# Permuted-group attention scores regrouped into a per-head hi/lo layout with paired matmuls, first-layer square sums moved earlier, and scheduler cost constants adjusted

A Trainium2 kernel in Tile, reviewed for correctness before it was run.

## The reference

~~~python
import math
import jax, jax.numpy as jnp
from jax import lax
import numpy as np
D_MODEL = 1024
BATCH = 1
SEQ = 512
DEPTH = 2
D_RNN = D_MODEL
N_LRU_BLOCKS = 8
LRU_BLOCK = D_RNN // N_LRU_BLOCKS
RNN_CONV_WIDTH = 4
LRU_C = 8.0
HEAD_DIM = 128
HEADS_PER_GROUP = 4
DILATED_GROUPS = ((128, 1), (512, 4), (2048, 16))
N_GROUPS = len(DILATED_GROUPS)
N_ATT_HEADS = N_GROUPS * HEADS_PER_GROUP
ATT_WIDTH = N_ATT_HEADS * HEAD_DIM
ATT_OUT_WIDTH = HEADS_PER_GROUP * HEAD_DIM
BLOCK = 128
ROPE_THETA = 10000.0
D_FF = 3 * D_MODEL
FFN_CONV_WIDTH = 3
EPS = 1e-6
NEG_INF = -1e30
IN_SPLITS = (D_RNN, D_RNN, ATT_WIDTH, ATT_WIDTH, ATT_WIDTH, D_MODEL, D_MODEL)
N_IN = sum(IN_SPLITS)
kernel_name = "hybrid_rglru_dilated_attn_convffn"
def rms_norm(x, g):
    x32 = x.astype(jnp.float32)
    y = x32 * lax.rsqrt(jnp.mean(x32 * x32, axis=-1, keepdims=True) + EPS)
    return (y * g.astype(jnp.float32)).astype(x.dtype)
def causal_depthwise_conv(x, w, b):
    width = w.shape[0]
    s = x.shape[1]
    xp = jnp.pad(x, ((0, 0), (width - 1, 0), (0, 0)))
    out = b
    for i in range(width):
        out = out + xp[:, i:i + s] * w[i]
    return out
def block_diag_linear(x, w, b):
    bsz, s, c = x.shape
    nb = w.shape[0]
    y = jnp.einsum('bsni,nij->bsnj', x.reshape(bsz, s, nb, c // nb), w)
    return y.reshape(bsz, s, c) + b
def rg_lru(x, wa, ba, wx, bx, lam):
    r = jax.nn.sigmoid(block_diag_linear(x, wa, ba).astype(jnp.float32))
    i = jax.nn.sigmoid(block_diag_linear(x, wx, bx).astype(jnp.float32))
    log_a = -LRU_C * r * jax.nn.softplus(-lam.astype(jnp.float32))
    a = jnp.exp(log_a)
    mult = jnp.sqrt(-jnp.expm1(2.0 * log_a))
    u = mult * (i * x.astype(jnp.float32))
    def combine(left, right):
        a_l, b_l = left
        a_r, b_r = right
        return a_l * a_r, a_r * b_l + b_r
    _, h = lax.associative_scan(combine, (a, u), axis=1)
    return h.astype(x.dtype)
def rotary(x, positions):
    half = x.shape[-1] // 2
    inv_freq = ROPE_THETA ** (-jnp.arange(half, dtype=jnp.float32) / half)
    ang = positions.astype(jnp.float32)[..., None] * inv_freq
    cos = jnp.cos(ang)[:, :, None, :]
    sin = jnp.sin(ang)[:, :, None, :]
    x32 = x.astype(jnp.float32)
    x1, x2 = x32[..., :half], x32[..., half:]
    return jnp.concatenate([x1 * cos - x2 * sin, x2 * cos + x1 * sin], axis=-1).astype(x.dtype)
def dilated_window_attention(q, k, v, dilation, span):
    bsz, s, h, dh = q.shape
    n = s // dilation
    nb = -(-n // BLOCK)
    n_pad = nb * BLOCK
    def to_blocks(t):
        t = t.reshape(bsz, n, dilation, h, dh).transpose(0, 2, 1, 3, 4)
        t = jnp.pad(t, ((0, 0), (0, 0), (0, n_pad - n), (0, 0), (0, 0)))
        return t.reshape(bsz, dilation, nb, BLOCK, h, dh)
    def with_prev(t):
        prev = jnp.pad(t, ((0, 0), (0, 0), (1, 0), (0, 0), (0, 0), (0, 0)))[:, :, :-1]
        return jnp.concatenate([prev, t], axis=3)
    qb = to_blocks(q)
    kw = with_prev(to_blocks(k))
    vw = with_prev(to_blocks(v))
    scores = jnp.einsum('bgnqhd,bgnkhd->bgnhqk', qb, kw).astype(jnp.float32)
    qi = jnp.arange(BLOCK)[:, None]
    kj = jnp.arange(2 * BLOCK)[None, :]
    dist = qi + BLOCK - kj
    blk = jnp.arange(nb)[:, None, None]
    valid = (dist >= 0)[None] & (dist <= span)[None] & ((blk > 0) | (kj >= BLOCK)[None])
    scores = jnp.where(valid[None, None, :, None], scores, NEG_INF)
    m = jnp.max(scores, axis=-1, keepdims=True)
    p = jnp.exp(scores - m)
    den = jnp.sum(p, axis=-1, keepdims=True)
    out = jnp.einsum('bgnhqk,bgnkhd->bgnqhd', (p / den).astype(v.dtype), vw)
    lse = (m + jnp.log(den))[..., 0].transpose(0, 1, 2, 4, 3)
    out = out.reshape(bsz, dilation, n_pad, h, dh)[:, :, :n].transpose(0, 2, 1, 3, 4).reshape(bsz, s, h, dh)
    lse = lse.reshape(bsz, dilation, n_pad, h)[:, :, :n].transpose(0, 2, 1, 3).reshape(bsz, s, h)
    return out, lse
def dilated_attention_mixer(q, k, v, positions, q_g, k_g):
    bsz, s, _ = q.shape
    q = q.reshape(bsz, s, N_ATT_HEADS, HEAD_DIM)
    k = k.reshape(bsz, s, N_ATT_HEADS, HEAD_DIM)
    v = v.reshape(bsz, s, N_ATT_HEADS, HEAD_DIM)
    q = rotary(rms_norm(q, q_g), positions) * (HEAD_DIM ** -0.5)
    k = rotary(rms_norm(k, k_g), positions)
    outs, lses = [], []
    for gi, (window, dilation) in enumerate(DILATED_GROUPS):
        hs = slice(gi * HEADS_PER_GROUP, (gi + 1) * HEADS_PER_GROUP)
        o, l = dilated_window_attention(q[:, :, hs], k[:, :, hs], v[:, :, hs], dilation, window // dilation)
        outs.append(o)
        lses.append(l)
    wts = jax.nn.softmax(jnp.stack(lses, axis=0), axis=0)
    o = jnp.sum(wts[..., None] * jnp.stack(outs, axis=0).astype(jnp.float32), axis=0)
    return o.reshape(bsz, s, ATT_OUT_WIDTH).astype(q.dtype)
def setup_inputs(seed: int = 0) -> dict:
    key = jax.random.key(seed)
    ks = jax.random.split(key, 24)
    f32 = jnp.float32
    def nrm(k, shape, scale):
        return jax.random.normal(k, shape, f32) * scale
    x = jax.random.normal(ks[0], (BATCH, SEQ, D_MODEL), f32)
    offsets = jax.random.randint(ks[1], (BATCH, 1), 0, 1024, dtype=jnp.int32)
    positions = offsets + jnp.arange(SEQ, dtype=jnp.int32)[None, :]
    a_pow = jax.random.uniform(ks[2], (DEPTH, D_RNN), f32, 0.9, 0.999)
    a0 = a_pow ** (1.0 / LRU_C)
    lru_lambda = jnp.log(a0) - jnp.log1p(-a0)
    return {
        "x": x,
        "positions": positions,
        "ln1_g": 1.0 + nrm(ks[3], (DEPTH, D_MODEL), 0.02),
        "w_in": nrm(ks[4], (DEPTH, D_MODEL, N_IN), D_MODEL ** -0.5),
        "rnn_conv_w": nrm(ks[5], (DEPTH, RNN_CONV_WIDTH, D_RNN), RNN_CONV_WIDTH ** -0.5),
        "rnn_conv_b": nrm(ks[6], (DEPTH, D_RNN), 0.01),
        "lru_wa": nrm(ks[7], (DEPTH, N_LRU_BLOCKS, LRU_BLOCK, LRU_BLOCK), LRU_BLOCK ** -0.5),
        "lru_ba": nrm(ks[8], (DEPTH, D_RNN), 0.01),
        "lru_wx": nrm(ks[9], (DEPTH, N_LRU_BLOCKS, LRU_BLOCK, LRU_BLOCK), LRU_BLOCK ** -0.5),
        "lru_bx": nrm(ks[10], (DEPTH, D_RNN), 0.01),
        "lru_lambda": lru_lambda,
        "q_norm_g": 1.0 + nrm(ks[11], (DEPTH, N_ATT_HEADS, HEAD_DIM), 0.02),
        "k_norm_g": 1.0 + nrm(ks[12], (DEPTH, N_ATT_HEADS, HEAD_DIM), 0.02),
        "proj_rnn": nrm(ks[13], (DEPTH, D_RNN, D_MODEL), D_RNN ** -0.5),
        "proj_attn": nrm(ks[14], (DEPTH, ATT_OUT_WIDTH, D_MODEL), ATT_OUT_WIDTH ** -0.5),
        "w_out": nrm(ks[15], (DEPTH, D_MODEL, D_MODEL), D_MODEL ** -0.5),
        "ln2_g": 1.0 + nrm(ks[16], (DEPTH, D_MODEL), 0.02),
        "w_up": nrm(ks[17], (DEPTH, D_MODEL, 2 * D_FF), D_MODEL ** -0.5),
        "ffn_conv_w": nrm(ks[18], (DEPTH, FFN_CONV_WIDTH, 2 * D_FF), FFN_CONV_WIDTH ** -0.5),
        "ffn_conv_b": nrm(ks[19], (DEPTH, 2 * D_FF), 0.01),
        "w_down": nrm(ks[20], (DEPTH, D_FF, D_MODEL), D_FF ** -0.5),
    }
def reference(x, positions, ln1_g, w_in, rnn_conv_w, rnn_conv_b, lru_wa, lru_ba, lru_wx, lru_bx,
              lru_lambda, q_norm_g, k_norm_g, proj_rnn, proj_attn, w_out, ln2_g, w_up,
              ffn_conv_w, ffn_conv_b, w_down):
    cuts = np.cumsum(IN_SPLITS)[:-1].tolist()
    for l in range(DEPTH):
        h = rms_norm(x, ln1_g[l])
        z = h @ w_in[l]
        xr, gr, q, k, v, g_rnn, g_att = jnp.split(z, cuts, axis=-1)
        xr = causal_depthwise_conv(xr, rnn_conv_w[l], rnn_conv_b[l])
        hr = rg_lru(xr, lru_wa[l], lru_ba[l], lru_wx[l], lru_bx[l], lru_lambda[l])
        y_rnn = hr * jax.nn.gelu(gr)
        y_att = dilated_attention_mixer(q, k, v, positions, q_norm_g[l], k_norm_g[l])
        merged = jax.nn.sigmoid(g_rnn) * (y_rnn @ proj_rnn[l]) + jax.nn.sigmoid(g_att) * (y_att @ proj_attn[l])
        x = x + merged @ w_out[l]
        h2 = rms_norm(x, ln2_g[l])
        u = causal_depthwise_conv(h2 @ w_up[l], ffn_conv_w[l], ffn_conv_b[l])
        u_gate, u_val = jnp.split(u, 2, axis=-1)
        x = x + (jax.nn.gelu(u_gate) * u_val) @ w_down[l]
    return x
_drawn_inputs = setup_inputs
def setup_inputs(seed=0):
    import zlib
    import numpy as np
    out = dict(_drawn_inputs(seed))
    spreads = {}
    factors = {'ln1_g': 5.515,
     'lru_ba': 21.874,
     'lru_bx': 8.0,
     'q_norm_g': 8.0,
     'k_norm_g': 8.0,
     'ffn_conv_b': 27.728,
     'ln2_g': 8.0,
     'rnn_conv_b': 2.839}
    for name, (base, spread) in spreads.items():
        noise = np.random.default_rng([zlib.crc32(name.encode()), seed]).standard_normal(out[name].shape)
        drawn = base * np.exp(spread * noise) if base else spread * noise
        out[name] = __import__('jax').numpy.asarray(drawn.astype(out[name].dtype))
    for name, factor in factors.items():
        out[name] = (out[name] * factor).astype(out[name].dtype)
    return out
~~~

## The kernel before

This version passed the check below.

Parts that the change does not touch are left out, as marked.

~~~python
import numpy as np
import concourse.bass as bass
import concourse.tile as tile
from concourse import mybir
F32 = mybir.dt.float32
F32R = mybir.dt.float32r
I32 = mybir.dt.int32
AF = mybir.ActivationFunctionType
ALU = mybir.AluOpType
AX = mybir.AxisListType
PSUM = bass.MemoryType.PSUM
L, S, D, FF, NH = 2, 512, 1024, 3072, 12
EPS = 1e-6
BIG = 1e30
NQ = 12
NS = 21
LOOK = 2
RAW = 2
BACK = 1500.0
BACK_END = 600.0
MARGIN = 1500.0
HOP = 6500.0
AT = 2
DEBUG = 0
# ... lines 25 to 29 left out
QK_GROUPS = {
# ... lines 31 to 33 left out
V_GROUPS = {
# ... lines 35 to 37 left out
ATT_ORDER = ["N1", "P1", "v0", "va", "P2", "N2", "P3", "P4", "vb"]
IN_ORDER = ("N1", "N2", "v0")
# ... lines 40 to 66 left out
GROUPS = [(l,) + g for l in range(L) for g in layer_groups()]
NUNITS = sum(g[3] // 2 for g in GROUPS)
# ... lines 69 to 83 left out
def pack_params(w):
    out = np.empty((L, 128, P_N), np.float32)
    def put(at, a):
        n = a.shape[1] // 128
        out[:, :, at:at + n] = a.reshape(L, n, 128).transpose(0, 2, 1)
# ... lines 89 to 100 left out
def constants():
    c = np.zeros((128, C_N), np.float32)
    c[:, C_ID:C_ID + 128] = np.eye(128)
    q = np.arange(128)[:, None]
    k = np.arange(128)[None, :]
    big = np.float32(BIG)
    zero = np.float32(0)
    c[:, C_M0:C_M0 + 128] = np.where(k >= q, zero, big)
    c[:, C_M0 + 128:C_M0 + 256] = np.where(k <= q, zero, big)
    c[:, C_M1:C_M1 + 128] = np.where(k <= q, zero, big)
    c[:, C_M2:C_M2 + 128] = np.where((k <= q) & (k % 4 == q % 4), zero, big)
    c[:, C_FR:C_FR + 64] = (10000.0 ** (-np.arange(64, dtype=np.float32) / np.float32(64)).astype(np.float64)).astype(np.float32)[None, :]
    return c
def two_pi_parts():
    tp = 2 * np.pi
    parts = []
    for _ in range(3):
        m, e = np.frexp(tp)
        p = np.ldexp(np.floor(m * 256) / 256, e)
        parts.append(float(p))
        tp -= p
    return parts + [float(np.float32(tp))]
class Chain:
    def __init__(self, gen, prio):
        self.gen, self.prio, self.done, self.req, self.end = gen, prio, False, {}, 0.0
    def step(self):
        try:
            self.req = next(self.gen)
        except StopIteration:
            self.done = True
def need(eng, t=0.0, at=0, s=0, q=0, y=0, after=()):
    return {"eng": eng, "t": t, "at": at, "s": s, "q": q, "y": y, "after": after}
def trunk(tc, wst, lruw, xT, pos, par, gqk, cst, yT):
    from contextlib import ExitStack
    nc = tc.nc
    with ExitStack() as ctx:
        cp = ctx.enter_context(tc.tile_pool(name="cp", bufs=1))
        ring = ctx.enter_context(tc.tile_pool(name="ring", bufs=3))
        sm = ctx.enter_context(tc.tile_pool(name="sm", bufs=4))
        dr = ctx.enter_context(tc.tile_pool(name="dr", bufs=4, space=bass.MemoryType.DRAM))
        xh = [cp.tile([128, 512], F32, name=f"xh{c}") for c in range(8)]
        xl = [cp.tile([128, 512], F32, name=f"xl{c}") for c in range(8)]
        whis = [cp.tile([128, 1024], F32, name=f"whi{j}") for j in range(3)]
        wlos = [cp.tile([128, 1024], F32, name=f"wlo{j}") for j in range(3)]
        for i in range(NQ):
            cp.tile([128, 4, 512], F32, name="quad", tag=f"quad{i}", bufs=1)
        for i in range(NS):
            cp.tile([128, 512], F32, name="slot", tag=f"slot{i}", bufs=1)
        ps_acc = ctx.enter_context(tc.tile_pool(name="ps_acc", bufs=4, space=PSUM))
        ps_at = ctx.enter_context(tc.tile_pool(name="ps_at", bufs=AT, space=PSUM))
        ps_y = ctx.enter_context(tc.tile_pool(name="ps_y", bufs=2, space=PSUM))
        ctx.enter_context(tc.manual_schedule())
        T = {"pe": 0.0, "dve": 0.0, "act": 0.0, "table": ""}
        TABLE = {AF.Exp: "e", AF.Tanh: "e", AF.Sqrt: "s", AF.Gelu_apprx_tanh: "g", AF.Sin: "n"}
        def size(ap):
            n = 1
            for d in ap.shape[1:]:
                n *= d
            return n
        def on_dve(n, dep, fast=1.0):
            wait = 130.0 if dep >= T["dve"] - 1.0 else 0.0
            T["dve"] = max(T["dve"], dep) + wait + 66.0 + n * 1.05 / fast
            return T["dve"]
        def act(out, src, func, dep=0.0, **kw):
            table = TABLE.get(func, T["table"])
            extra = 1283.0 if table != T["table"] else 0.0
            T["table"] = table
            nc.scalar.activation(out, src, func, **kw)
            ap = 93.0 * ((not isinstance(kw.get("scale", 1.0), float)) + ("bias" in kw) + ("accum_out" in kw))
            T["act"] = max(T["act"], dep) + extra + ap + 93.0 + 0.834 * size(out)
            return T["act"]
        def copy(out, src, dep=0.0):
            nc.scalar.copy(out, src)
            T["act"] = max(T["act"], dep) + 93.0 + 0.834 * size(out)
            return T["act"]
        def tt(out, a, b, op, dep=0.0):
            nc.vector.tensor_tensor(out, a, b, op=op)
            return on_dve(size(out), dep)
        def stt(out, a, s, b, op0, op1, dep=0.0):
            nc.vector.scalar_tensor_tensor(out, a, s, b, op0=op0, op1=op1)
            return on_dve(size(out) + 60, dep)
        def ts(out, a, s1, s2, op0, op1=None, dep=0.0):
            if op1 is None:
                nc.vector.tensor_scalar(out, a, s1, None, op0=op0)
            else:
                nc.vector.tensor_scalar(out, a, s1, s2, op0=op0, op1=op1)
            return on_dve(size(out), dep, 1.6)
        def recip(out, a, dep=0.0):
            nc.vector.reciprocal(out, a)
            return on_dve(6 * size(out), dep)
        def on_pe(n, passes=1):
            T["pe"] += passes * max(109.0, n / 2.4 + 2.0)
        def rr(ap):
            return ap.bitcast(F32R)
        def mm3(ps, ah, al, bh, bl, first, last):
            nc.tensor.matmul(ps, rr(ah), rr(bh), start=first, stop=False)
            nc.tensor.matmul(ps, rr(ah), rr(bl), start=False, stop=False)
            nc.tensor.matmul(ps, rr(al), rr(bh), start=False, stop=last)
            on_pe(size(ps), 3)
        def transpose(out, src):
            nc.tensor.transpose(out, src, ident)
            on_pe(128)
        chains = []
        y_free = [2]
        at_free = [0.0] * AT
        serial = [0]
        def fits(c):
            r = c.req
            return (len(sslots) >= r["s"] and len(quads) >= r["q"] and y_free[0] >= r["y"]
                    and sum(f < 1e18 for f in at_free) >= r["at"] and all(d.done for d in r["after"]))
        def advance(c):
            e = c.req["eng"]
            c.step()
            c.end = T[e]
            if c.done:
                chains.remove(c)
        def start(gen, prio=None):
            if prio is None:
                serial[0] += 1
                prio = serial[0]
            c = Chain(gen, prio)
            c.step()
            if not c.done:
                chains.append(c)
                chains.sort(key=lambda c: c.prio)
            return c
        def ready(c, limit):
            r, now = c.req, T["pe"]
            if not fits(c):
                return False
            t = max([r["t"]] + [d.end for d in r["after"]])
            if r["eng"] == "pe":
                return t + MARGIN <= now and (r["at"] == 0 or sorted(at_free)[r["at"] - 1] + MARGIN <= now)
            e = T[r["eng"]]
            return e - now < limit and t <= max(e, now)
        def offer(limit):
            more = True
            while more:
                more = False
                for c in chains:
                    if ready(c, limit):
                        advance(c)
                        more = True
                        break
        def push(c):
            e = c.req["eng"]
            T[e] = max([T[e], c.req["t"]] + [d.end for d in c.req["after"]])
            advance(c)
        def force():
            for c in chains:
                if fits(c):
                    push(c)
                    return
            raise RuntimeError("no chain can go on: %d %d %d %s " % (len(sslots), len(quads), y_free[0], at_free) + str(
                [(c.gen.__qualname__, {k: v for k, v in c.req.items() if k != "after"}, [d.done for d in c.req["after"]]) for c in chains]))
        def ensure(c):
            while not c.done:
                if fits(c):
                    push(c)
                else:
                    force()
        def split(hi, lo, src, t=0.0, strided=False):
            yield need("act", t)
            t = copy(rr(hi), src, t)
            if strided:
                T["act"] = t = t + 0.834 * size(src)
            yield need("dve", t)
            t = tt(rr(lo), src, hi, ALU.subtract, t)
            if strided:
                T["dve"] = t = t + 1.05 * size(src)
            return t
        quads, sslots, place = list(range(NQ)), list(range(NS)), {}
        def qalloc():
            while not quads:
                force()
            i = quads.pop(0)
            t = cp.tile([128, 4, 512], F32, name="quad", tag=f"quad{i}", bufs=1)
            place[id(t)] = (quads, i, t)
            return t
        def salloc():
            while not sslots:
                force()
            i = sslots.pop(0)
            t = cp.tile([128, 512], F32, name="slot", tag=f"slot{i}", bufs=1)
            place[id(t)] = (sslots, i, t)
            return t
        def free(*ts_):
            for t in ts_:
                pool, i, _ = place.pop(id(t))
                pool.append(i)
        def bank():
            at_free.remove(min(at_free))
            at_free.append(float("inf"))
            return ps_at.tile([128, 512], F32, name="at", tag="at")
        def bank_done(t):
            at_free[at_free.index(float("inf"))] = t
        def small(shape, name, bufs=4):
            return sm.tile([128] + shape, F32, name=name, tag=name, bufs=bufs)
        unit_no = [0, 0]
        raws, halves, units = {}, {}, {}
        def load(upto):
            while unit_no[0] <= upto and unit_no[0] < NUNITS:
                u = unit_no[0]
                raws[u] = ring.tile([128, 1024], F32, name="wraw", tag="wraw", bufs=RAW)
# ... lines 305 to 310 left out
                unit_no[0] += 1
        def prefetch_hi(upto):
            while unit_no[1] <= upto and unit_no[1] < NUNITS:
                u = unit_no[1]
                load(u)
                raw = raws.pop(u)
                hi = whis[u % 3]
                halves[u] = (raw, hi, copy(rr(hi), raw, T["pe"] if u > LOOK else 0.0))
                unit_no[1] += 1
        def prefetch_lo():
            for u in list(halves):
                raw, hi, t = halves.pop(u)
                lo = wlos[u % 3]
                units[u] = (hi, lo, tt(rr(lo), raw, hi, ALU.subtract, t))
                load(u + RAW)
        x, xquad, at_x = [None] * 8, [], [0]
        def load_x(src, queue, upto=8):
            while len(xquad) < 2:
                q = qalloc()
                for i in range(4):
                    x[4 * len(xquad) + i] = q[:, i]
                xquad.append(q)
                at_x[0] = 0
            while at_x[0] < upto:
                c = at_x[0]
                queue.dma_start(x[c], src[c * 128:c * 128 + 128, :])
                at_x[0] += 1
        def drop_x(after):
# ... lines 339 to 341 left out
        prm = [cp.tile([128, P_N], F32, name=f"prm{l}") for l in range(L)]
        const = cp.tile([128, C_N], F32, name="const")
        posi = cp.tile([128, 4], I32, name="posi")
        warm = cp.tile([128, 1], F32, name="warm")
        idle = cp.tile([128, 512], mybir.dt.bfloat16, name="idle")
        nc.vector.memset(idle, 0.0)
        spin = ps_at.tile([128, 512], F32, name="at", tag="at")
# ... lines 349 to 357 left out
        ones = cp.tile([128, 128], F32, name="ones")
        bias = cp.tile([128, 2], F32, name="bias")
# ... lines 360 to 362 left out
        cos = cp.tile([128, 4, 64], F32, name="cos")
        sns = cp.tile([128, 4, 2, 64], F32, name="sns")
# ... lines 365 to 391 left out
        sp4 = cp.tile([128, L, 2, 8], F32, name="sp4")
        hb = cp.tile([128, L, 16], F32, name="hb")
# ... lines 394 to 422 left out
        xdram = dr.tile([D, S], F32, name="xdram", bufs=1)
        ssq = cp.tile([128, 512], F32, name="ssq")
# ... lines 425 to 439 left out
        def norm_chunk(l, which, c, dep):
            operand[c] = start(norm_operand(l, which, c, dep))
            if not cold[0]:
                square_chunk(c, dep)
        def square_chunk(c, dep):
            square[c] = start(norm_square(c, dep, (square[0],) if c else ()), 50 if cold[0] else serial[0] + 50)
        def norm_finish(which):
# ... lines 447 to 458 left out
            rbc = cp.tile([128, 512], F32, name="rbc", tag="rbc", bufs=1)
# ... lines 460 to 481 left out
        class QK:
            def __init__(self, l, name):
# ... lines 484 to 487 left out
                self.qg = []
                self.rs_done = Chain(None, 0)
            def bank(self, r, ps):
                t = salloc()
                copy(t, ps, T["pe"])
                self.qg.append(t)
            def end(self):
                c = rope_chain[self.name] = start(self.chain())
                self.prio = c.prio
            def squares(self, r):
                yield need("act", after=(scale["norm"],))
                rc = scale["rc"][:, r:r + 1]
                for j in range(4):
                    junk = small([128], "junk", 1)
                    act(junk, self.qg[r][:, j * 128:j * 128 + 128], AF.Square, scale=rc, accum_out=self.msq[:, 4 * r + j:4 * r + j + 1])
            def chain(self):
                yield need("act", T["act"], q=2)
                th, tl = qalloc(), qalloc()
                sd = small([4, 2, 2], "sd", 2)
                rs = small([4, 2, 2], "rs" + self.name, 1)
                qkt[self.name] = (th, tl, rs)
                sq = [start(self.squares(r), self.prio) for r in range(4)]
                subs = [start(self.block(r, (sq[r],)), self.prio) for r in range(4)]
                yield need("act", after=sq)
                mv = self.msq.rearrange("p (r a b) -> p r b a", r=4, a=2)
                act(sd[:, :, 0, :], mv[:, :, 0, :], AF.Sqrt, bias=eps128)
                t = act(sd[:, :, 1, :], mv[:, :, 1, :], AF.Sqrt, bias=eps1, scale=1.0 / 128)
                yield need("dve", t)
                t = recip(sd, sd, t)
                self.t_rs = tt(rs, sd, scale["rcx"], ALU.mult, t)
                self.rs_done.done = True
                yield need("dve", after=subs)
            def block(self, r, after):
                th, tl, rs = qkt[self.name]
                t = self.qg[r]
                v = t.rearrange("p (j h f) -> p j h f", j=4, h=2)
# ... lines 524 to 526 left out
                self.left -= 1
                if not self.left:
                    free(self.g)
                w = t2.rearrange("p (j h f) -> p j h f", j=4, h=2)
                tt(w, v, sns[:, r].unsqueeze(1).to_broadcast([128, 4, 2, 64]), ALU.mult, e)
                e = tt(v, v, cos[:, r].unsqueeze(1).unsqueeze(1).to_broadcast([128, 4, 2, 64]), ALU.mult, T["dve"])
                tt(v[:, :, 0, :], v[:, :, 0, :], w[:, :, 1, :], ALU.add, e)
                e = tt(v[:, :, 1, :], v[:, :, 1, :], w[:, :, 0, :], ALU.add)
                free(t2)
                if self.name in IN_ORDER:
                    yield need("act", e, after=(self.rs_done,))
                    e = max(e, self.t_rs)
                    for j in range(2):
                        kq = t[:, (2 * j + 1) * 128:(2 * j + 2) * 128]
                        e = act(kq, kq, AF.Copy, e, scale=rs[:, r, 1, j:j + 1])
                else:
                    yield need("dve", e, after=(self.rs_done,))
                    w = t.rearrange("p (j k d) -> p j k d", j=2, k=2)
                    rq = rs[:, r].rearrange("p k j -> p j k").unsqueeze(3).to_broadcast([128, 2, 2, 128])
                    e = tt(w, w, rq, ALU.mult, max(e, self.t_rs))
                yield need("pe", e, at=1)
                ps = bank()
                for j in range(4):
                    transpose(ps[:, j * 128:j * 128 + 128], t[:, j * 128:j * 128 + 128])
                free(t)
                if self.name in IN_ORDER:
                    bl = slice(r * 128, r * 128 + 128)
                    outs = [w[:, :, bl] for w in (th, tl)]
                    ps = ps.rearrange("p (j t) -> p j t", j=4)
                else:
                    outs = [w.rearrange("p j (q b a) -> p j q b a", q=4, b=4)[:, :, :, r] for w in (th, tl)]
                    ps = ps.rearrange("p (j a q) -> p j q a", j=4, q=4)
                bank_done((yield from split(*outs, ps, T["pe"], self.name not in IN_ORDER)))
        class V:
            def __init__(self, l, name):
                self.name = name
                self.t = qalloc()
            def bank(self, r, ps):
                act(self.t[:, r, :], ps, AF.Copy, T["pe"], scale=scale["rc"][:, r:r + 1])
            def end(self):
                vt[self.name] = self.t
                v_done[self.name].done = True
                v_done[self.name].end = T["act"]
                if self.name not in IN_ORDER:
                    d = dr.tile([S, 512], F32, name="vorder", tag="vorder", bufs=2)
                    nc.gpsimd.dma_start(d.rearrange("(b p) c -> p b c", p=128), self.t)
                    nc.gpsimd.dma_start(self.t, d.rearrange("(p r) c -> p r c", r=4))
                    v_done[self.name].end += 2 * HOP
        def score_steps(half, s, p0, p12, st0, st12):
            hq, lq, rsn = qkt["N1" if s < 2 else "N2"]
            hp, lp, _ = qkt[f"P{s + 1}"]
            yield need("pe", at=1)
            ps = bank()
            bs = (2 * (half % 2), 2 * (half % 2) + 1)
            todo = []
            for b in bs:
                o = (b % 2) * 256
                q = slice(b * 128, b * 128 + 128)
                if half < 2:
                    j = 2 * (s % 2)
                    lo = 128 if b == 0 else 0
                    k = slice(b * 128 - 128 + lo, b * 128 + 128)
                    out = ps[:, o + lo:o + 256]
                    mm3(out, hq[:, j, q], lq[:, j, q], hq[:, j + 1, k], lq[:, j + 1, k], True, True)
                    todo.append((p0[:, b, lo:256], out, rsn[:, b, 0, j // 2:j // 2 + 1], const[:, C_M0 + lo:C_M0 + 256]))
                else:
                    for g in range(2):
                        out = ps[:, o + g * 128:o + g * 128 + 128]
                        mm3(out, hp[:, 2 * g, q], lp[:, 2 * g, q], hp[:, 2 * g + 1, q], lp[:, 2 * g + 1, q], True, True)
                        m = C_M1 + 128 * g
                        todo.append((p12[:, b, g * 128:g * 128 + 128], out, None, const[:, m:m + 128]))
            t = T["pe"]
            yield need("dve", t)
            P, st = (p0, st0) if half < 2 else (p12, st12)
            if half == 0:
                nc.vector.memset(P[:, 0, 0:128], BIG)
                on_dve(128, 0.0, 2.0)
            for out, src, r, m in todo:
                t = tt(out, src, m, ALU.add, t) if r is None else stt(out, src, r, m, ALU.mult, ALU.add, t)
            bank_done(t)
            nc.vector.tensor_reduce(st[:, bs[0]:bs[0] + 2, 0], P[:, bs[0]:bs[0] + 2], op=ALU.min, axis=AX.X)
            t = on_dve(512, t)
            yield need("act", t)
            for b in bs:
                t = act(P[:, b], P[:, b], AF.Exp, t, scale=-1.0, bias=st[:, b, 0:1], accum_out=st[:, b, 1:2])
        def attention(s, after, me):
            gn, gp = "N1" if s < 2 else "N2", f"P{s + 1}"
            yield need("pe", q=1, after=after)
            prio = me["c"].prio
            pq = qalloc()
            flat = pq.rearrange("p a b -> p (a b)")
            p0 = flat[:, 0:1024].rearrange("p (b k) -> p b k", b=4)
            p12 = flat[:, 1024:2048].rearrange("p (r k) -> p r k", r=4)
            st0, st12 = small([4, 2], "st0", 3), small([4, 2], "st12", 3)
            subs = [start(score_steps(h, s, p0, p12, st0, st12), prio) for h in range(4)]
            yield need("act", after=subs[:2])
            stp = small([4, 2], "stp", 3)
            d = dr.tile([4, 32, 4, 2], F32, name="stats", tag="stats")
            nc.scalar.dma_start(d.rearrange("b a r k -> (a r) b k"), st0)
            nc.sync.dma_start(stp, d.rearrange("b a r k -> (b a) r k"))
            t_dma = T["act"] + HOP
            yield need("dve", t_dma, after=subs)
            free(*qkt[gp][:2])
            if s % 2:
                free(*qkt[gn][:2])
            mx, e2, dd, f = small([4], "mx", 2), small([2, 4], "e2", 2), small([2, 4], "dd", 2), small([2, 4], "f", 3)
            t = tt(mx, stp[:, :, 0], st12[:, :, 0], ALU.min)
            tt(e2[:, 0], mx, stp[:, :, 0], ALU.subtract, t)
            t = tt(e2[:, 1], mx, st12[:, :, 0], ALU.subtract)
            yield need("act", t)
            t = act(e2, e2, AF.Exp, t)
            yield need("dve", t)
            tt(dd[:, 0], e2[:, 0], stp[:, :, 1], ALU.mult, t)
            t = tt(dd[:, 1], e2[:, 1], st12[:, :, 1], ALU.mult)
            t = tt(mx, dd[:, 0], dd[:, 1], ALU.add, t)
            t = recip(mx, mx, t)
            t = tt(f, e2, mx.unsqueeze(1).to_broadcast([128, 2, 4]), ALU.mult, t)
            f0 = small([4], "f0", 3)
            d = dr.tile([4, 32, 4], F32, name="back", tag="back")
# ... lines 646 to 649 left out
            for r in range(4):
                t = act(p12[:, r], p12[:, r], AF.Copy, t, scale=f[:, 1, r:r + 1])
            yield need("act", t, s=1, y=2, after=(v_done["v0"], v_done["va" if s < 2 else "vb"]))
            y_free[0] -= 2
            yp = ps_y.tile([128, 512], F32, name="y", tag="y")
            y0 = ps_y.tile([128, 512], F32, name="y", tag="y")
            va = vt["va" if s < 2 else "vb"]
            y = salloc()
            subs = [start(values_perm(s, p12, yp, va, t, y), prio), start(values_nat(s, p0, y0, vt["v0"], f0, t_f0), prio)]
            yield need("dve", after=subs)
            free(pq)
            t = tt(y, y, y0, ALU.add, max(c.end for c in subs))
            y_free[0] += 2
            yield need("act", t, s=2)
            yh, yl = salloc(), salloc()
            yield from split(yh, yl, y, t)
            free(y)
            yatt[s] = (yh, yl)
            if s % 2:
                free(va)
            if s == 3:
                free(vt["v0"])
        def values_perm(s, p12, yp, va, t_p, y):
            yield need("act", q=1)
            w = qalloc()
# ... lines 675 to 677 left out
            for h in range(2):
                yield need("pe", t_p, at=1)
                ps = bank()
                for i in range(4):
                    transpose(ps[:, i * 128:i * 128 + 128], p12[:, 2 * h + i // 2, (i % 2) * 128:(i % 2) * 128 + 128])
                t = yield from split(w[:, 0], w[:, 1], ps, T["pe"])
                bank_done(t)
                vh, vl = (w[:, k].rearrange("p (r g d) -> p r g d", r=2, g=2) for k in (2, 3))
                t = yield from split(vh, vl, vs[:, 2 * h:2 * h + 2, :, s % 2])
                yield need("pe", max(t, e))
                for i in range(4):
                    b = slice(i * 128, i * 128 + 128)
                    o = (i // 2) * 256
                    nc.tensor.matmul(yp[:, o:o + 256].rearrange("p (k t) -> p k t", k=2), rr(w[:, 2, b]), rr(w[:, 0:2, b]), start=i == 0, stop=False)
# ... lines 692 to 699 left out
            free(w)
        def values_nat(s, p0, y0, v0, f0, t_f0):
            yield need("act", s=4)
            vh, vl, ph, pl = salloc(), salloc(), salloc(), salloc()
# ... lines 704 to 739 left out
        class Scaled:
            def __init__(self, l, j):
                self.l, self.j, self.t = l, j, []
            def bank(self, i, ps):
                t = salloc()
                self.at = tt(t, ps, scale["bc"], ALU.mult, T["pe"])
                self.t.append(t)
        class XR:
            def __init__(self, l, j):
                self.l, self.j, self.t = l, j, qalloc()
            def bank(self, i, ps):
                self.at = tt(self.t[:, i], ps, scale["bc"], ALU.mult, T["pe"])
            def end(self):
# ... lines 753 to 805 left out
        class GR:
            def __init__(self, l, j):
                self.j, self.q = j, qalloc()
            def bank(self, i, ps):
                self.at = tt(self.q[:, i], ps, scale["bc"], ALU.mult, T["pe"])
            def end(self):
# ... lines 812 to 827 left out
        class Gate:
            def __init__(self, l, j, wide):
                self.kind, self.j, self.t, self.held = "a" if wide else "n", j, [], []
                if wide and (quads or len(sslots) < 6):
                    self.held.append(qalloc())
                    self.t = [self.held[0][:, i] for i in range(4)]
            def bank(self, i, ps):
                if not self.held or len(self.t) < 4:
                    self.t.append(salloc())
# ... lines 837 to 843 left out
        class PA:
            def __init__(self, l, j):
                self.j = j
            def bank(self, i, ps):
                q = mg["a", self.j][i]
                stt(q, q, 1.0, ps, ALU.add, ALU.mult, T["pe"])
# ... lines 850 to 853 left out
        class PR:
            def __init__(self, l, j):
# ... lines 856 to 858 left out
                mg["m", j] = self.m = (qalloc(), qalloc())
            def bank(self, i, ps):
                q = mg["n", self.j][i]
                t = stt(q, q, 1.0, ps, ALU.add, ALU.mult, T["pe"])
# ... lines 863 to 875 left out
        class WO:
            def __init__(self, l, j):
                self.l, self.j = l, j
            def bank(self, i, ps):
                c = 4 * self.j + i
                e = stt(x[c], ps, 0.5, x[c], ALU.mult, ALU.add, T["pe"])
# ... lines 882 to 909 left out
        class FV(Scaled):
# ... lines 911 to 919 left out
            def chunk(self, i):
                yield need("act", s=1)
                acc = salloc()
                e = yield from conv3(self.l, 24 + 4 * self.j + i, self.t[i], acc)
                q = ff["gg", self.j][:, i]
                e = tt(q, q, acc, ALU.mult, e)
                free(self.t[i], acc)
                ah, al = ff["a", self.j]
                yield from split(ah[:, i], al[:, i], q, e)
        class WD:
            def __init__(self, l, j):
                self.l, self.j = l, j
            def bank(self, i, ps):
                c = 4 * (self.j % 2) + i
                e = tt(x[c], x[c], ps, ALU.add, T["pe"])
                if self.j >= 2:
                    if self.l == L - 1:
# ... lines 937 to 948 left out
        raw = raws.pop(0)
        nc.sync.dma_start(const, cst)
        nc.sync.dma_start(posi, pos)
        nc.sync.dma_start(prm[0][:, P_CW:], par[0, :, P_CW:])
        nc.sync.dma_start(prm[1], par[1])
        hi, lo = whis[0], wlos[0]
        for k in range(2):
            ks = slice(k * 512, k * 512 + 512)
            push(operand[k])
            t = copy(rr(hi[:, ks]), raw[:, ks])
            push(operand[k])
            t = tt(rr(lo[:, ks]), raw[:, ks], hi[:, ks], ALU.subtract, t)
        units[0] = (hi, lo, t)
        unit_no[1] = 1
        load(2)
        load_x(xT, nc.sync, 6)
        prefetch_hi(1)
        prefetch_lo()
        load_x(xT, nc.sync, 8)
        ensure(operand[2])
        ensure(operand[3])
        T["pe"] = T["dve"] = T["act"] = max(T["dve"], T["act"])
        serial[0] = 100
        makers = {"xr": XR, "gr": GR, "pa": PA, "pr": PR, "wo": WO, "fg": FG, "fv": FV, "wd": WD,
                  "ga": lambda l, j: Gate(l, j, True), "gn": lambda l, j: Gate(l, j, False)}
        u = 0
        for l, name, _, nk, k0, _ in GROUPS:
            kind = name.rstrip("0123456789")
            j = int(name[len(kind):]) if name[len(kind):] else 0
            tok = name in QK_GROUPS or name in V_GROUPS
            if name == "N1":
                for n in V_GROUPS:
                    v_done[n] = Chain(None, 0)
            if name == "xr0":
                rnn["load"] = start(lru_weights(l, (att_chain[3],)))
            if DEBUG:
                print(l, name, "pe %.0f dve %.0f act %.0f" % (T["pe"] / 1e3, T["dve"] / 1e3, T["act"] / 1e3), len(sslots), len(quads), [(c.gen.__qualname__.split("<locals>.")[-1], c.req["eng"], c.req["t"] // 1e3) for c in chains])
            if name == "pr1":
                load_x(xT if l == 0 else xdram, nc.sync)
            banks = [ps_acc.tile([128, 512], F32, name="acc", tag="acc") for _ in range(4)]
            for uu in range(nk // 2):
                if u == 2:
                    ts(rr(ones), const[:, C_ID:C_ID + 128], 0.0, 1.0, ALU.mult, ALU.add)
                    for c in range(8):
                        square_chunk(c, 0.0)
                    cold[0] = False
                    scale["next"] = scale["norm"] = start(norm_finish(0), 60)
                if u == 3:
                    start(rope_tables(), 70)
                    start(lru_consts(), 80)
                prefetch_hi(u + LOOK)
                last_unit = uu == nk // 2 - 1
                if last_unit:
                    if scale.get("next") and name not in QK_GROUPS:
                        ensure(scale.pop("next"))
                    if name in QK_GROUPS:
                        evac = QK(l, name)
                    elif name in V_GROUPS:
                        evac = V(l, name)
                    else:
                        evac = makers[kind](l, j)
                for k in (2 * uu, 2 * uu + 1):
                    if kind == "pa":
                        ensure(att_chain[k])
                    elif kind == "pr":
                        ensure(rnn[f"g{k // 4}"])
                    elif kind == "wo":
                        ensure(mg["c", k])
                    elif name in ("N1", "fg0"):
                        ensure(operand[k])
                    elif kind == "wd":
                        ensure(ff["v", 3 * (j // 2) + k // 4])
                hi, lo, t = units.pop(u)
                T["pe"] = max(T["pe"], t)
                u += 1
                for b in range(4):
                    bs = slice(b * 128, b * 128 + 128)
                    for kk in range(2):
                        if kk:
# ... lines 1028 to 1040 left out
                        if tok:
                            ts_ = slice(b * 128, b * 128 + 128)
                            ws = slice(kk * 512, kk * 512 + 512)
                            mm3(banks[b], ah[:, ts_], al[:, ts_], hi[:, ws], lo[:, ws], first, last)
                        else:
                            ws = slice(kk * 512 + b * 128, kk * 512 + b * 128 + 128)
                            mm3(banks[b], hi[:, ws], lo[:, ws], ah, al, first, last)
                    if last_unit:
                        evac.bank(b, banks[b])
                    if b == 1:
                        prefetch_lo()
# ... lines 1052 to 1057 left out
def kernel(**inputs):
    import concourse.bacc as _bacc
    from concourse.bass_utils import run_bass_kernel_spmd as _run
    w = {k: np.asarray(v) for k, v in inputs.items()}
    gq, gk = w["q_norm_g"], w["k_norm_g"]
    gqk = np.stack([np.concatenate([a[:, g * 4 + s] for g, s in QK_GROUPS[n] for a in (gq, gk)], axis=1) for n in QK_GROUPS], axis=1)
    lru = np.concatenate([w[n].transpose(0, 2, 1, 3).reshape(L, 128, 1024) for n in ("lru_wa", "lru_wx")], axis=2)
    arrays = {
        "wst": pack_weights(w),
# ... lines 1067 to 1074 left out
    args = [nc.dram_tensor(k, a.shape, mybir.dt.from_np(a.dtype), kind="ExternalInput").ap() for k, a in arrays.items()]
    args.append(nc.dram_tensor("yT", (D, S), F32, kind="ExternalOutput").ap())
# ... lines 1077 to 1081 left out
~~~

## The change

For the dilated heads, each of a P group's two quads now holds one head, laid out as q-hi, q-lo, k-hi, k-lo. One 256-column matmul then yields qh·kh and qh·kl together, and a 128-column matmul adds ql·kh. The vector engine adds the mask and the second half. Scores are processed one permuted block at a time. The first norm's squares are spread over units 0 and 2, and the cost model for PE and accumulating activations is retuned.

~~~diff
--- before.py
+++ after.py
@@ -165,9 +165,9 @@
             table = TABLE.get(func, T["table"])
             extra = 1283.0 if table != T["table"] else 0.0
             T["table"] = table
             nc.scalar.activation(out, src, func, **kw)
-            ap = 93.0 * ((not isinstance(kw.get("scale", 1.0), float)) + ("bias" in kw) + ("accum_out" in kw))
+            ap = 93.0 * ((not isinstance(kw.get("scale", 1.0), float)) + ("bias" in kw) + 2.5 * ("accum_out" in kw))
             T["act"] = max(T["act"], dep) + extra + ap + 93.0 + 0.834 * size(out)
             return T["act"]
         def copy(out, src, dep=0.0):
             nc.scalar.copy(out, src)
@@ -188,9 +188,9 @@
         def recip(out, a, dep=0.0):
             nc.vector.reciprocal(out, a)
             return on_dve(6 * size(out), dep)
         def on_pe(n, passes=1):
-            T["pe"] += passes * max(109.0, n / 2.4 + 2.0)
+            T["pe"] += passes * max(109.0, n / 2.4 + 13.3)
         def rr(ap):
             return ap.bitcast(F32R)
         def mm3(ps, ah, al, bh, bl, first, last):
             nc.tensor.matmul(ps, rr(ah), rr(bh), start=first, stop=False)
@@ -258,18 +258,13 @@
                 if fits(c):
                     push(c)
                 else:
                     force()
-        def split(hi, lo, src, t=0.0, strided=False):
+        def split(hi, lo, src, t=0.0):
             yield need("act", t)
             t = copy(rr(hi), src, t)
-            if strided:
-                T["act"] = t = t + 0.834 * size(src)
             yield need("dve", t)
-            t = tt(rr(lo), src, hi, ALU.subtract, t)
-            if strided:
-                T["dve"] = t = t + 1.05 * size(src)
-            return t
+            return tt(rr(lo), src, hi, ALU.subtract, t)
         quads, sslots, place = list(range(NQ)), list(range(NS)), {}
         def qalloc():
             while not quads:
                 force()
@@ -548,16 +543,23 @@
                 ps = bank()
                 for j in range(4):
                     transpose(ps[:, j * 128:j * 128 + 128], t[:, j * 128:j * 128 + 128])
                 free(t)
+                t = T["pe"]
                 if self.name in IN_ORDER:
                     bl = slice(r * 128, r * 128 + 128)
-                    outs = [w[:, :, bl] for w in (th, tl)]
                     ps = ps.rearrange("p (j t) -> p j t", j=4)
+                    t = yield from split(th[:, :, bl], tl[:, :, bl], ps, t)
                 else:
-                    outs = [w.rearrange("p j (q b a) -> p j q b a", q=4, b=4)[:, :, :, r] for w in (th, tl)]
-                    ps = ps.rearrange("p (j a q) -> p j q a", j=4, q=4)
-                bank_done((yield from split(*outs, ps, T["pe"], self.name not in IN_ORDER)))
+                    ps = ps.rearrange("p (g k a q) -> p g k q a", g=2, k=2, q=4)
+                    ws = [w.rearrange("p (k h) (q b a) -> p k h q b a", h=2, q=4, b=4)[:, :, :, :, r] for w in (th, tl)]
+                    yield need("act", t)
+                    for g in range(2):
+                        t = copy(rr(ws[g][:, :, 0]), ps[:, g], t)
+                    yield need("dve", t)
+                    for g in range(2):
+                        t = tt(rr(ws[g][:, :, 1]), ps[:, g], ws[g][:, :, 0], ALU.subtract, t)
+                bank_done(t)
         class V:
             def __init__(self, l, name):
                 self.name = name
                 self.t = qalloc()
@@ -571,45 +573,54 @@
                     d = dr.tile([S, 512], F32, name="vorder", tag="vorder", bufs=2)
                     nc.gpsimd.dma_start(d.rearrange("(b p) c -> p b c", p=128), self.t)
                     nc.gpsimd.dma_start(self.t, d.rearrange("(p r) c -> p r c", r=4))
                     v_done[self.name].end += 2 * HOP
-        def score_steps(half, s, p0, p12, st0, st12):
+        def score_steps(half, s, p0, st0):
             hq, lq, rsn = qkt["N1" if s < 2 else "N2"]
-            hp, lp, _ = qkt[f"P{s + 1}"]
             yield need("pe", at=1)
             ps = bank()
-            bs = (2 * (half % 2), 2 * (half % 2) + 1)
+            j = 2 * (s % 2)
             todo = []
-            for b in bs:
-                o = (b % 2) * 256
+            for b in (2 * half, 2 * half + 1):
+                lo = 128 if b == 0 else 0
                 q = slice(b * 128, b * 128 + 128)
-                if half < 2:
-                    j = 2 * (s % 2)
-                    lo = 128 if b == 0 else 0
-                    k = slice(b * 128 - 128 + lo, b * 128 + 128)
-                    out = ps[:, o + lo:o + 256]
-                    mm3(out, hq[:, j, q], lq[:, j, q], hq[:, j + 1, k], lq[:, j + 1, k], True, True)
-                    todo.append((p0[:, b, lo:256], out, rsn[:, b, 0, j // 2:j // 2 + 1], const[:, C_M0 + lo:C_M0 + 256]))
-                else:
-                    for g in range(2):
-                        out = ps[:, o + g * 128:o + g * 128 + 128]
-                        mm3(out, hp[:, 2 * g, q], lp[:, 2 * g, q], hp[:, 2 * g + 1, q], lp[:, 2 * g + 1, q], True, True)
-                        m = C_M1 + 128 * g
-                        todo.append((p12[:, b, g * 128:g * 128 + 128], out, None, const[:, m:m + 128]))
+                k = slice(b * 128 - 128 + lo, b * 128 + 128)
+                out = ps[:, (b % 2) * 256 + lo:(b % 2) * 256 + 256]
+                mm3(out, hq[:, j, q], lq[:, j, q], hq[:, j + 1, k], lq[:, j + 1, k], True, True)
+                todo.append((p0[:, b, lo:256], out, rsn[:, b, 0, j // 2:j // 2 + 1], const[:, C_M0 + lo:C_M0 + 256]))
             t = T["pe"]
             yield need("dve", t)
-            P, st = (p0, st0) if half < 2 else (p12, st12)
             if half == 0:
-                nc.vector.memset(P[:, 0, 0:128], BIG)
+                nc.vector.memset(p0[:, 0, 0:128], BIG)
                 on_dve(128, 0.0, 2.0)
             for out, src, r, m in todo:
-                t = tt(out, src, m, ALU.add, t) if r is None else stt(out, src, r, m, ALU.mult, ALU.add, t)
+                t = stt(out, src, r, m, ALU.mult, ALU.add, t)
             bank_done(t)
-            nc.vector.tensor_reduce(st[:, bs[0]:bs[0] + 2, 0], P[:, bs[0]:bs[0] + 2], op=ALU.min, axis=AX.X)
-            t = on_dve(512, t)
+            yield from row_min_exp(p0, st0, 2 * half, 2, t)
+        def row_min_exp(P, st, b0, n, t):
+            nc.vector.tensor_reduce(st[:, b0:b0 + n, 0], P[:, b0:b0 + n], op=ALU.min, axis=AX.X)
+            t = on_dve(256 * n, t)
             yield need("act", t)
-            for b in bs:
+            for b in range(b0, b0 + n):
                 t = act(P[:, b], P[:, b], AF.Exp, t, scale=-1.0, bias=st[:, b, 0:1], accum_out=st[:, b, 1:2])
+        def score_perm(b, s, p12, st12):
+            yield need("pe", at=1)
+            ps = bank()
+            bs = slice(b * 128, b * 128 + 128)
+            v = ps.rearrange("p (g k t) -> p g k t", g=2, k=2)
+            for g in range(2):
+                w = qkt[f"P{s + 1}"][g]
+                nc.tensor.matmul(v[:, g], rr(w[:, 0, bs]), rr(w[:, 2:4, bs]), start=True, stop=False)
+                nc.tensor.matmul(v[:, g, 0], rr(w[:, 1, bs]), rr(w[:, 2, bs]), start=False, stop=True)
+                on_pe(256)
+                on_pe(128)
+            t = T["pe"]
+            yield need("dve", t)
+            P = p12[:, b].rearrange("p (g t) -> p g t", g=2)
+            t = tt(P, v[:, :, 0], const[:, C_M1:C_M1 + 256].rearrange("p (g t) -> p g t", g=2), ALU.add, t)
+            t = tt(P, P, v[:, :, 1], ALU.add, t)
+            bank_done(t)
+            yield from row_min_exp(p12, st12, b, 1, t)
         def attention(s, after, me):
             gn, gp = "N1" if s < 2 else "N2", f"P{s + 1}"
             yield need("pe", q=1, after=after)
             prio = me["c"].prio
@@ -617,9 +628,10 @@
             flat = pq.rearrange("p a b -> p (a b)")
             p0 = flat[:, 0:1024].rearrange("p (b k) -> p b k", b=4)
             p12 = flat[:, 1024:2048].rearrange("p (r k) -> p r k", r=4)
             st0, st12 = small([4, 2], "st0", 3), small([4, 2], "st12", 3)
-            subs = [start(score_steps(h, s, p0, p12, st0, st12), prio) for h in range(4)]
+            subs = [start(score_steps(h, s, p0, st0), prio) for h in range(2)]
+            subs += [start(score_perm(b, s, p12, st12), prio) for b in range(4)]
             yield need("act", after=subs[:2])
             stp = small([4, 2], "stp", 3)
             d = dr.tile([4, 32, 4, 2], F32, name="stats", tag="stats")
             nc.scalar.dma_start(d.rearrange("b a r k -> (a r) b k"), st0)
@@ -986,18 +998,25 @@
             if name == "pr1":
                 load_x(xT if l == 0 else xdram, nc.sync)
             banks = [ps_acc.tile([128, 512], F32, name="acc", tag="acc") for _ in range(4)]
             for uu in range(nk // 2):
+                if u == 0:
+                    for c in range(4):
+                        square_chunk(c, 0.0)
+                        ensure(square[c])
+                prefetch_hi(u + LOOK)
                 if u == 2:
+                    ensure(operand[6])
+                    ensure(operand[7])
+                    for c in range(4, 8):
+                        square_chunk(c, 0.0)
+                        ensure(square[c])
                     ts(rr(ones), const[:, C_ID:C_ID + 128], 0.0, 1.0, ALU.mult, ALU.add)
-                    for c in range(8):
-                        square_chunk(c, 0.0)
                     cold[0] = False
                     scale["next"] = scale["norm"] = start(norm_finish(0), 60)
                 if u == 3:
                     start(rope_tables(), 70)
                     start(lru_consts(), 80)
-                prefetch_hi(u + LOOK)
                 last_unit = uu == nk // 2 - 1
                 if last_unit:
                     if scale.get("next") and name not in QK_GROUPS:
                         ensure(scale.pop("next"))
~~~

## The check

The check is the build for the chip, then a run in the instruction-level simulator with its race detector on. The run must end, and the outputs must be finite and agree with the reference within bounds. The ways it can end:

A. it passes
B. a data race: two accesses to the same memory (SBUF, PSUM or DRAM) that nothing orders, a PSUM bank conflict among them
C. a semaphore race: a wait that different increments can meet, or an increment or clear that is not ordered with a wait and can change what the wait sees
D. deadlock or hang: instructions wait on each other for ever, whether the build finds the cycle, the simulator stops, or the run times out
E. NaN or inf turns up in an output or on the way
F. wrong values: finite, but they differ from the reference by more than the check allows
G. a read of memory that was never written or still holds another tile's data, or an access out of bounds
H. the build refuses the kernel: no space, an operand or instruction that the hardware rules do not allow, or a check of the builder such as low-precision accumulation
I. the chip stops the program with an error

## The review, before the run

**New P layout.**
- The write view is `"p (k h) (q b a) -> p k h q b a"` with `h=2, q=4, b=4`, so `a` is 32. Indexing `[:, :, :, :, r]` picks `b`.
- Plane 2k+h gives w[:,0]=q hi, w[:,1]=q lo, w[:,2]=k hi, w[:,3]=k lo.
- The source view `"p (g k a q) -> p g k q a"` reads column g·256+k·128+4a+q. The transposes wrote columns in the order q0, k0, q1, k1, so `ps[:, g]` is one head's q and k.
- Token 4a+q of block r lands at q·128+r·32+a, the same permutation as before.
- Four blocks r fill both quads completely, so no stale bytes remain for the matmuls.
- Each operand has three free dimensions, as the old `p j q a` form had.
- Both planes are written through `rr`, as F32R.

**Matmuls and written bits.**
- `v[:, g]` takes 256 columns with `start=True`. `v[:, g, 0]` then accumulates 128 columns with `start=False, stop=True`.
- The start of g=1 clears the written bits of the whole bank, per the Trainium skill's "PSUM — Partial Sum Buffer". It clears bits and not data.
- Nothing accumulates into g=0 after that, so its values survive.
- The old code also issued four starts in one bank and then read all of it.
- Columns 128–255 of each head are never named by a `stop` matmul. The same skill page says `last_mm` has no observable effect. `values_perm` already issues a 256-wide matmul with `stop=False` into a `(k t)` view. A stricter group check in the tools remains a small doubt.

**Arithmetic.**
- The three products are the same ones `mm3` formed.
- The sum is v0+mask and then +v1. A valid mask entry is 0, and an invalid one stays at 1e30.
- `const[:, C_M1:C_M1 + 256]` covers M1 and M2, because the old index was `C_M1 + 128 * g`.
- Each `tensor_tensor` has one PSUM input.
- All of `p12[:, b]` is written before the reduction.

**Order and lifetimes.**
- In `score_perm` all four matmuls are issued before the `dve` yield. Tile orders both reads after them and holds the bank slot until both are done.
- `bank()` and `bank_done(t)` are balanced on every path. Each `score_steps` and `score_perm` chain holds one of the two `at` banks and never asks for a second.
- `subs[:2]` are still the two p0 halves, so the `st0` DMA follows its four minima and sums.
- `free(*qkt[gp][:2])` still waits for all six subs.
- `row_min_exp` with n=1 reduces [128,1,256] to [128,1], which is a legal shape.
- `st12` gets both columns for all four b.

**First-layer squares.**
- `square[0]` is finished before chunks 1–3, which depend on it.
- All eight x loads are issued before the loop.
- Operands 0–3 are already done at u=0. `ensure(operand[6])` and `ensure(operand[7])` only pull work forward.
- `ones` is now written after the squares but still before `norm_finish` starts. This is safe if `norm_square` accumulates into `ssq` and does not use `ones`. The name and the `(square[0],)` dependency suggest so, but its body is left out.
- Moving `prefetch_hi(u + LOOK)` earlier reuses `whis[(u+2)%3]`. At u=2 that is unit 1's buffer, whose matmuls were already issued.

**Helper signature.** `split` lost `strided`. Every visible caller passes at most four arguments. A hidden caller passing a fifth would stop the build.

**Schedule shift.**
- The new costs (for 512 columns, 226.6 ns in place of 215.3 ns per pass) change the interleaving.
- The 12 quads are tight: N1, P1, v0, va, P2 and N2 take 10, and one attention with its value quad makes 12. By P3, P1's pair should have been released by attention 0.
- `fits` guards chain allocations, and `force` drains when a pool is empty.
- Small rings such as `mx` with 2 buffers would block only if three attentions sat inside one short DVE–ACT–DVE window.

The least trusted place is this altered interleaving against the fixed pools. Next come the unseen body of `norm_square` and the partial `stop`. None shows a concrete failure.

A 82%, B 2%, C 1%, D 4%, E 1%, F 4%, G 2%, H 4%, I 0%

Forecast: A

## The result

The version passed the check. It also gave the right result on a Trainium2 chip.

## Which parts matter

Each of these was run through the same check:

- the change without its part at lines 169 to 169 (from `ap = 93.0 * ((not isinstance(kw.get("scale", 1.0), float)) + ("bias" i`) of the kernel before: passed the check
- the change without its part at lines 192 to 192 (from `T["pe"] += passes * max(109.0, n / 2.4 + 2.0)`) of the kernel before: passed the check

## Why

The change holds because the new P layout is written and read by the same index rule, and because the matmul order in `score_perm` suits the written bits of a shared PSUM bank.

**Layout.** `"p (k h) (q b a) -> p k h q b a"` with `h=2` puts plane 2k+h at k = q or k and h = hi or lo. `copy(rr(ws[g][:, :, 0]), ps[:, g], t)` fills planes 0 and 2. The subtract into `ws[g][:, :, 1]` fills planes 1 and 3.

`score_perm` reads `w[:, 0, bs]` as q hi, `w[:, 1, bs]` as q lo and `w[:, 2:4, bs]` as k hi and k lo side by side. Writing `(h k)` instead of `(k h)` would have made planes 2 and 3 q lo and k lo: finite, wrong scores. The four blocks r cover all of b, so each quad is fully written once its four block chains are done.

**Written bits.** Both heads of a block share one bank and every partition quadrant. For each g the loop issues the `start=True` matmul and then its `start=False` partner on `v[:, g, 0]`. The start for g=1 clears the bank's bits, but g=0 has nothing left to add.

Had the loop issued both starts first and the partners after, the partner of g=0 would have found its bits clear. It would have overwritten qh·kh with ql·kh. That rule is on the Trainium skill's page "PSUM — Partial Sum Buffer".

**PSUM operands.** `t = tt(P, v[:, :, 0], const[...` and `t = tt(P, P, v[:, :, 1], ALU.add, t)` each take one PSUM tensor. Adding `v[:, :, 0]` and `v[:, :, 1]` in one instruction would have taken two, and by the same page the second reads as zeros, which drops qh·kl.

The mask is 0 or 1e30. An unmasked score therefore gets the three products that `mm3` formed, summed in another order, and a masked one stays at 1e30.

**Banks and names.** `score_perm` asks for one bank and gives it back with `bank_done(t)` after both reads. Four such chains can therefore take turns on `AT = 2` banks. In `block`, `free(t)` comes before `t = T["pe"]`. With the two swapped, `place.pop(id(t))` would have looked up a number instead of the tile and stopped the build.

**Consumers.** `attention` still waits on `subs[:2]` for the two p0 halves before it sends `st0`. It waits on all six chains before `free(*qkt[gp][:2])`.

**Squares.** `square[0]` is ensured before the chunks that depend on it. `ones` is now written after the eight square chains and before `norm_finish` is started. Had `norm_square` read `ones`, this order could have been a read of unwritten memory, since no earlier write of `ones` is printed. Its body is not printed, and the pass closes the question.

**What the runs decide.** With the old accumulation cost, and separately with the old matmul cost, the check passes too. Neither constant is needed for the pass.

They reach the kernel only through `T`, which steers the order of issue. So the rest of the change passed under the full set of constants and with each of the two old ones put back.

The new layout, the paired matmuls, the moved squares and the moved `prefetch_hi` were not run apart from one another. How close the outputs come to the bounds, how near the pools come to running out, and whether the change saves time are not shown.

## On a chip

The result states that this version also gave the right output on a Trainium2 chip, so the main question after a simulator pass is answered for that run. By the Trainium skill's page "PSUM — Partial Sum Buffer", written-bit mistakes raise no error on the chip and show only in a comparison with a reference, which is what that run gave. Speed on the chip, and how well the new cost constants match it, rest on nothing shown.

## The review in hindsight

The forecast was right.

The step that decided it was the one on written bits: the start of g=1 clears the bank's written bits, and "Nothing accumulates into g=0 after that, so its values survive." It rests on the issue order inside `for g in range(2)`. The plane-by-plane decoding of the new view closed the other large risk.

The review put least trust in the altered interleaving. The two runs with an old cost constant put back also pass. The outcome therefore does not hang on either constant, though they do not measure how much room the pools have.

The quad count is incomplete. It lists N1, P1, v0, va, P2, N2 and one attention. It does not mention the two quads that `load_x` takes through `qalloc()`. Where those are given back is among the lines left out, so the sum of 12 was not a proof either way. The review also leaned on `fits` and `force`, which are no proof either, since `force` raises an error when no chain fits.

The doubts over a hidden caller of `split`, over `norm_square` and over the columns without a `stop` matmul were fairly marked as open. The pass closed them.

## What to carry to other kernels

When several accumulation groups share a PSUM bank and a partition quadrant, check the order in which their matmuls are issued: a group must be complete before the next `start=True` clears the bank's bits, or its next matmul overwrites instead of adding. When a sum is moved from PSUM accumulation to the vector engine, check that each instruction takes at most one PSUM tensor. When a layout is regrouped, work out the plane index from the writer's view and compare it with every index that the reader uses. Here a kernel whose cost model steers the order of issue passed under each set of constants that was run, but that shows nothing about other sets.
